# A change to a kernel

A Trainium2 kernel in Tile. Each change is traced through the code before it is run; then its result is given, and at the end why.

## The inputs

From the reference program:

~~~python
D_MODEL = 2048
BATCH = 1
SEQ = 1024
DEPTH = 1
D_MIX = D_MODEL
POOL_WIDTH = D_MIX // 2
SSM_WIDTH = D_MIX - POOL_WIDTH
POOL_WINDOWS = (2, 4, 8, 16)
N_POOL_GROUPS = len(POOL_WINDOWS)
POOL_GROUP = POOL_WIDTH // N_POOL_GROUPS
SSM_GROUP = 16
N_SSM_GROUPS = SSM_WIDTH // SSM_GROUP
SSM_STATE = 64
PLE_DIM = 256
EPS = 1e-6
DT_MIN = 1e-3
DT_MAX = 1e-1
A_RE_MAX = -1e-4
kernel_name = "hybrid_pool_s5_parallel_heads"
_drawn_inputs = setup_inputs
def setup_inputs(seed: int = 0) -> dict:
    key = jax.random.key(seed)
    ks = jax.random.split(key, 20)
    f32 = jnp.float32
    n = lambda k, shape, s: jax.random.normal(k, shape, f32) * s
    x = jax.random.normal(ks[0], (BATCH, SEQ, D_MODEL), f32)
    p = jax.random.normal(ks[1], (DEPTH, BATCH, SEQ, PLE_DIM), f32)
    norm_gain = 1.0 + n(ks[2], (DEPTH, D_MODEL), 0.02)
    w_in = n(ks[3], (DEPTH, D_MODEL, 2 * D_MIX), D_MODEL ** -0.5)
    w_pool = n(ks[4], (DEPTH, N_POOL_GROUPS, POOL_GROUP, POOL_GROUP), POOL_GROUP ** -0.5)
    pool_scale = 1.0 + n(ks[5], (DEPTH, POOL_WIDTH), 0.02)
    a_re = -0.5 + n(ks[6], (DEPTH, N_SSM_GROUPS, SSM_STATE), 0.01)
    a_im = (math.pi * jnp.arange(SSM_STATE, dtype=f32))[None, None, :] + n(
        ks[7], (DEPTH, N_SSM_GROUPS, SSM_STATE), 0.01)
    log_dt = jax.random.uniform(ks[8], (DEPTH, N_SSM_GROUPS), f32,
                                math.log(DT_MIN), math.log(DT_MAX))
    b_scale = (2.0 * SSM_GROUP) ** -0.5
    b_re = n(ks[9], (DEPTH, N_SSM_GROUPS, SSM_STATE, SSM_GROUP), b_scale)
    b_im = n(ks[10], (DEPTH, N_SSM_GROUPS, SSM_STATE, SSM_GROUP), b_scale)
    c_scale = SSM_STATE ** -0.5
    c_re = n(ks[11], (DEPTH, N_SSM_GROUPS, SSM_GROUP, SSM_STATE), c_scale)
    c_im = n(ks[12], (DEPTH, N_SSM_GROUPS, SSM_GROUP, SSM_STATE), c_scale)
    d_skip = n(ks[13], (DEPTH, SSM_WIDTH), 1.0)
    w_glu = n(ks[14], (DEPTH, SSM_WIDTH, 2 * SSM_WIDTH), SSM_WIDTH ** -0.5)
    w_out = n(ks[15], (DEPTH, D_MIX, D_MODEL), D_MIX ** -0.5)
    w_ple = n(ks[16], (DEPTH, PLE_DIM, D_MODEL), PLE_DIM ** -0.5)
    w_ple_gate = n(ks[17], (DEPTH, D_MODEL, D_MODEL), D_MODEL ** -0.5)
    final_gain = 1.0 + n(ks[18], (D_MODEL,), 0.02)
    return {"x": x, "p": p, "norm_gain": norm_gain, "w_in": w_in, "w_pool": w_pool,
            "pool_scale": pool_scale, "a_re": a_re, "a_im": a_im, "log_dt": log_dt,
            "b_re": b_re, "b_im": b_im, "c_re": c_re, "c_im": c_im, "d_skip": d_skip,
            "w_glu": w_glu, "w_out": w_out, "w_ple": w_ple, "w_ple_gate": w_ple_gate,
            "final_gain": final_gain}
def setup_inputs(seed=0):
    import zlib
    import numpy as np
    out = dict(_drawn_inputs(seed))
    spreads = {}
    factors = {'norm_gain': 5.666,
     'pool_scale': 22.026,
     'a_re': 64.0,
     'a_im': 41.92,
     'log_dt': 42.184,
     'b_re': 58.896,
     'b_im': 58.88,
     'c_re': 59.28,
     'c_im': 58.264,
     'final_gain': 8.054,
     'p': 7.946,
     'w_ple': 7.938,
     'w_ple_gate': 8.0}
    for name, (base, spread) in spreads.items():
        noise = np.random.default_rng([zlib.crc32(name.encode()), seed]).standard_normal(out[name].shape)
        drawn = base * np.exp(spread * noise) if base else spread * noise
        out[name] = __import__('jax').numpy.asarray(drawn.astype(out[name].dtype))
    for name, factor in factors.items():
        out[name] = (out[name] * factor).astype(out[name].dtype)
    return out
~~~

## The kernel

This version passes the check below. Parts that the changes do not touch are left out, as marked.

~~~python
from contextlib import ExitStack
import concourse.bass as bass
import concourse.tile as tile
from concourse import mybir
from concourse._compat import with_exitstack
from concourse.masks import make_identity
F32 = mybir.dt.float32
F32R = mybir.dt.float32r
I32 = mybir.dt.int32
AF = mybir.ActivationFunctionType
ALU = mybir.AluOpType
PSUM = bass.MemoryType.PSUM
DRAM = bass.MemoryType.DRAM
P = 128
L = 1024
HT = 512
D = 2048
KD = D // P
W = 1024
KW = W // P
G = 64
N = 64
C = 16
T = 8
NC = L // T
EPS = 1e-6
A_RE_MAX = -1e-4
MAGIC = 12582912.0
NAW = 4
LW = 1
S0 = 40
X0, X1, X2 = 4, 6, 12
NW = 6
@with_exitstack
def hybrid_trunk(ctx: ExitStack, tc: tile.TileContext, x, p, norm_gain, w_in, w_pool, pool_scale,
                 a_re, a_im, log_dt, b_re, b_im, c_re, c_im, d_skip, w_glu, w_out, w_ple,
                 w_ple_gate, final_gain, out):
    nc = tc.nc
    sp = nc.sync
    dve = nc.vector
    act = nc.scalar
    pool = nc.gpsimd
    pe = nc.tensor
    x = x[0]
    p = p[0, 0]
# ... lines 46 to 48 left out
    w_glu = w_glu[0].rearrange("(k p) c -> p k c", p=P)
    w_out = w_out[0].rearrange("(k p) c -> p k c", p=P)
    w_ple = w_ple[0].rearrange("(k p) c -> p k c", p=P)
    w_ple_gate = w_ple_gate[0].rearrange("(k p) c -> p k c", p=P)
    cst = ctx.enter_context(tc.tile_pool(name="cst", bufs=1))
    s_p = ctx.enter_context(tc.tile_pool(name="s_p", bufs=32))
    q_p = ctx.enter_context(tc.tile_pool(name="q_p", bufs=2))
    r_p = ctx.enter_context(tc.tile_pool(name="r_p", bufs=3))
    w_p = ctx.enter_context(tc.tile_pool(name="w_p", bufs=NW))
    st_p = ctx.enter_context(tc.tile_pool(name="st_p", bufs=11))
    mm_p = ctx.enter_context(tc.tile_pool(name="mm_p", bufs=4, space=PSUM))
    aux_p = ctx.enter_context(tc.tile_pool(name="aux_p", bufs=4, space=PSUM))
    dr = ctx.enter_context(tc.tile_pool(name="dr", bufs=1, space=DRAM))
    ctx.enter_context(tc.manual_schedule())
    xT_d = dr.tile([D, L], F32, name="xT_d")
    u_d = dr.tile([W, T, NC], F32, name="u_d")
    g_d = dr.tile([W, T, NC], F32, name="g_d")
    sg_d = dr.tile([W, L], F32, name="sg_d")
    pg_d = dr.tile([W, L], F32, name="pg_d")
    ya_d = dr.tile([W, L], F32, name="ya_d")
    h_d = dr.tile([D, L], F32, name="h_d")
    B_d = dr.tile([P, G, P], F32, name="B_d")
    L_d = dr.tile([P, G, P], F32, name="L_d")
    K_d = dr.tile([G * C * P + P], F32, name="K_d")
    def st(dt=F32, shape=(P, HT), name="st"):
        return st_p.tile(list(shape), dt, tag="st", name=name)
    def slot(name):
        return s_p.tile([P, 2, HT], F32R, tag="S", name=name)
    def aux(name="aux"):
        return aux_p.tile([P, HT], F32, tag="aux", name=name)
    def f(ap):
        return ap.bitcast(F32)
    def tt(eng, o, a, b, op):
        eng.tensor_tensor(out=o, in0=a, in1=b, op=op)
    def ts(eng, o, a, s1, op0, s2=None, op1=None):
        if op1 is None:
            eng.tensor_scalar(out=o, in0=a, scalar1=s1, scalar2=None, op0=op0)
        else:
            eng.tensor_scalar(out=o, in0=a, scalar1=s1, scalar2=s2, op0=op0, op1=op1)
    def stt(o, a, s, b, op0, op1):
        dve.scalar_tensor_tensor(out=o, in0=a, scalar=s, in1=b, op0=op0, op1=op1)
    ident = cst.tile([P, P], F32, name="ident")
    make_identity(nc, ident)
    ones = cst.tile([P, P], F32, name="ones")
    dve.memset(ones, 1.0)
    inv = cst.tile([P, 16], F32, name="inv")
    for i in range(16):
        pool.memset(inv[:, i:i + 1], 1.0 / (i + 1))
    sgn = cst.tile([P, 2], F32, name="sgn")
# ... lines 98 to 101 left out
    mhalf = cst.tile([P, 4], F32, name="mhalf")
    pool.memset(mhalf, -0.5)
    AR = cst.tile([P, 64], F32, name="AR")
    AI = cst.tile([P, 64], F32, name="AI")
    AR2 = cst.tile([P, 64], F32, name="AR2")
    AI2 = cst.tile([P, 64], F32, name="AI2")
    tA = cst.tile([P, 64], F32, name="tA")
    tB = cst.tile([P, 64], F32, name="tB")
    dT = cst.tile([64, 16], F32, name="dT")
    same = cst.tile([64, C], F32, name="same")
    parT = cst.tile([P, 24], F32, name="parT")
    mask = cst.tile([P, T], F32, name="mask")
# ... lines 114 to 117 left out
    rstd = cst.tile([P, L], F32, tag="rs", name="rstd")
    ssq = cst.tile([P, 2, 4, 9], F32, name="ssq")
    rs4 = cst.tile([P, 2, 4], F32, name="rs4")
    chunks = []
    steps = []
    def chunk(ap, nk):
        chunks.append({"ap": ap, "nk": nk, "raw": None, "last": None})
        return len(chunks) - 1
    def step(ch, kk, mats, pre=(), post=()):
        chunks[ch]["last"] = len(steps)
        steps.append({"ch": ch, "kk": kk, "mats": mats, "pre": list(pre), "post": list(post),
                      "w": None, "nw": 1, "dur": 1.28 * len(mats)})
    def wide_step(ch, mats, post=()):
        if ch is not None:
            chunks[ch]["last"] = len(steps)
        steps.append({"ch": ch, "kk": None, "mats": mats, "pre": [], "post": list(post),
                      "w": None, "nw": 0 if ch is None else 2, "dur": 0.64 * len(mats)})
    acts = {}
    banks = {}
    bg = []
    clock = [0.0, 0.0]
    late = []
    def store(o, i, n=1):
        late.append([n, o, i])
    def emit_stores(every=False):
        for e in list(late):
            e[0] -= 1
            if e[0] < 0 or every:
                late.remove(e)
                sp.dma_start(out=e[1], in_=e[2])
    def load(c):
        ch = chunks[c]
        ch["raw"] = r_p.tile([P, 4, P], F32, tag="raw", name="raw")
        o = ch["raw"][:, 0:ch["nk"]]
        if len(ch["ap"].shape) == 2:
            o = o.rearrange("p a c -> p (a c)")
        sp.dma_start(out=o, in_=ch["ap"])
    def split(s):
        sd = steps[s]
        if sd["ch"] is None:
            return
        if sd["kk"] is None:
            raw = chunks[sd["ch"]]["raw"].rearrange("p a c -> p (a c)")
            sd["w"] = split_wide(raw)
            return
        raw = chunks[sd["ch"]]["raw"][:, sd["kk"]:sd["kk"] + 2]
        w = w_p.tile([P, 2, 2, P], F32R, tag="w", name="w")
        act.copy(out=w[:, 0], in_=raw)
        tt(dve, w[:, 1], raw, f(w[:, 0]), ALU.subtract)
        sd["w"] = w
    def split_wide(raw):
        hi, lo = (w_p.tile([P, 2, 2, P], F32R, tag="w", name="w").rearrange(
            "p a b c -> p (a b c)") for _ in range(2))
        act.copy(out=hi, in_=raw)
        tt(dve, lo, raw, f(hi), ALU.subtract)
        return hi, lo
    def run_mats(s):
        sd = steps[s]
        w = sd["w"]
        if sd["kk"] is None:
            for key, new, ak, cols, wk, start, stop, *part in sd["mats"]:
                part = part[0] if part else slice(0, HT)
                if start:
                    banks[key] = new()
                hi, lo = w or acts[wk]
                a = acts[ak]
                for j, (ai, b) in enumerate(((0, hi), (0, lo), (1, hi))):
                    pe.matmul(out=banks[key][:, part], lhsT=a[:, ai, cols], rhs=b[:, part],
                              start=start and j == 0, stop=stop and j == 2)
            return
        for key, ks, start, stop in sd["mats"]:
            if start:
                banks[key] = mm_p.tile([P, HT], F32, tag="mm", name="mm")
        for i in range(2):
            for j, (wi, ai) in enumerate(((0, 0), (0, 1), (1, 0))):
                for key, ks, start, stop in sd["mats"]:
                    a = acts[ks[i]]
                    pe.matmul(out=banks[key], lhsT=w[:, wi, i], rhs=a[:, ai],
                              start=start and i == 0 and j == 0, stop=stop and i == 1 and j == 2)
    SA = 4
    state = {"split": 0, "load": 0}
    def emit_loads():
        while state["load"] < len(chunks):
            c = state["load"]
            if c >= 3 and chunks[c - 3]["last"] >= state["split"]:
                return
            load(c)
            state["load"] += 1
    def emit(s):
        emit_loads()
        emit_stores()
        while (state["split"] <= min(s + SA, len(steps) - 1)
               and sum(d["nw"] for d in steps[s:state["split"] + 1]) <= NW):
            ch = steps[state["split"]]["ch"]
            if ch is not None and ch >= state["load"]:
                emit_loads()
                if ch >= state["load"]:
                    break
            split(state["split"])
            state["split"] += 1
        sd = steps[s]
        for fn in sd["pre"]:
            fn()
        while clock[1] <= clock[0]:
# ... lines 222 to 225 left out
        run_mats(s)
        clock[0] += sd["dur"]
        for fn in sd["post"]:
            fn()
        sd["w"] = None
    def block(wap, ks, halves, akey, bkey, post):
        n = len(ks)
        for c0 in range(0, n, 4):
            nk = min(4, n - c0)
            ch = chunk(wap[:, c0:c0 + nk], nk)
            for kk in range(0, nk, 2):
                k = c0 + kk
                mats = [((bkey, h), [(akey(ks[k + i]), h) for i in range(2)], k == 0, k + 2 == n)
                        for h in halves]
                last = k + 2 == n
                step(ch, kk, mats, post=[(lambda h=h: post(h)) for h in halves] if last else ())
    xq = {}
    def x_load(h, j, half=None):
        def ld(o, c, n):
            sp.dma_start(out=o, in_=x[h * HT:(h + 1) * HT, c:c + n].rearrange(
                "(t q) c -> q t c", q=P))
        if h and j == 7:
            xq[h, j] = [st(name="xl").rearrange("p (t c) -> p t c", t=4) for _ in range(2)]
            for d in range(2):
                ld(xq[h, j][d], j * 256 + d * P, P)
            return
        if h:
            t = s_p.tile([P, 4, 256], F32, tag="S", name="xs")
        else:
            if j % 4 == 0 and not half:
                xq["t"] = q_p.tile([P, 4, 4, 256], F32, tag="Q", name="xq")
            t = xq["t"][:, j % 4]
        xq[h, j] = [t[:, :, 0:P], t[:, :, P:]]
        xq["w", h, j] = t
        if half is None:
            ld(t, j * 256, 256)
        else:
            ld(xq[h, j][half], j * 256 + half * P, P)
    def x_proc(h, j, ds=(0, 1)):
        for d in ds:
            xr = xq[h, j][d]
            k = 2 * j + d
            b = aux()
            for i in range(4):
                pe.transpose(b[:, i * P:(i + 1) * P], xr[:, i], ident)
            xt = st(name="xt")
            act.copy(out=xt, in_=b)
            sl = slot("hn")
            acts[("hn", k), h] = sl
            ts(dve, sl[:, 0], xt, parT[:, k:k + 1], ALU.mult)
            stt(sl[:, 1], xt, parT[:, k:k + 1], f(sl[:, 0]), ALU.mult, ALU.subtract)
            store(xT_d[k * P:(k + 1) * P, h * HT:(h + 1) * HT], xt, 2)
    def x_sq(h, j):
        junk = st(name="junk")
        xr = xq.pop((h, j))
        if h and j == 7:
            for i in range(4):
                for d in range(2):
                    act.activation(out=junk[:, 0:P], in_=xr[d][:, i], func=AF.Square,
                                   accum_out=ssq[:, h, i, j + d:j + d + 1])
            return
        w = xq.pop(("w", h, j))
        for i in range(4):
            act.activation(out=junk[:, 0:256], in_=w[:, i], func=AF.Square,
                           accum_out=ssq[:, h, i, j:j + 1])
    def x_rstd_a(h):
        dve.tensor_reduce(out=rs4[:, h], in_=ssq[:, h, :, 0:8 + h], axis=mybir.AxisListType.X, op=ALU.add)
        ts(dve, rs4[:, h], rs4[:, h], 1.0 / D, ALU.mult, EPS, ALU.add)
        tt(pool, rs4[:, h], rs4[:, h], mhalf, ALU.pow)
    def x_rstd_d(h):
        dg = st(name="dg")
        for i in range(4):
            ts(dve, dg[:, i * P:(i + 1) * P], ident, rs4[:, h, i:i + 1], ALU.mult)
        xq["dg", h] = dg
    def x_rstd_b(h):
        b = aux()
        dg = xq.pop(("dg", h))
        for i in range(4):
            pe.matmul(out=b[:, i * P:(i + 1) * P], lhsT=ones, rhs=dg[:, i * P:(i + 1) * P],
                      start=True, stop=True)
        act.copy(out=rstd[:, h * HT:(h + 1) * HT], in_=b)
    def rs(h):
        return rstd[:, h * HT:(h + 1) * HT]
    def u_post(mb):
        def post(h):
            o = st(name="u")
            b = banks.pop((("u", mb), h))
            tt(dve, o.rearrange("p (t k) -> p k t", t=T), b.rearrange("p (k t) -> p k t", t=T),
               rs(h).rearrange("p (k t) -> p k t", t=T), ALU.mult)
            store(u_d[mb * P:(mb + 1) * P, :, h * 64:(h + 1) * 64],
                  o.rearrange("p (t k) -> p t k", t=T))
        return post
    held = []
    def gate_post(nm, mb, dst):
        def post(h):
            b = banks.pop(((nm, mb), h))
            tt(dve, b, b, rs(h), ALU.mult)
            s = st(name="gs")
            act.activation(out=s, in_=b, func=AF.Sigmoid)
            held.append((s, b))
            if h:
                for i in range(2):
                    s, b = held.pop(0)
                    tt(dve, s, s, b, ALU.mult)
                    store(dst[mb * P:(mb + 1) * P, i * HT:(i + 1) * HT], s, 2)
        return post
    def hn_key(k):
        return ("hn", k)
    ALLK = list(range(KD))
    def in_cols(col):
        return w_in[:, :, col * P:(col + 1) * P]
    def u_raw(mb):
        o = xq["u", mb] = st(name="u")
        dve.tensor_copy(out=o.rearrange("p (t k) -> p k t", t=T),
                        in_=banks.pop((("u", mb), 0)).rearrange("p (k t) -> p k t", t=T))
    def u_scale(mb):
        o = xq.pop(("u", mb))
        ov = o.rearrange("p (t k) -> p t k", t=T)
        tt(dve, ov, ov, rs(0).rearrange("p (k t) -> p t k", t=T), ALU.mult)
        store(u_d[mb * P:(mb + 1) * P, :, 0:64], ov)
    NH = 4
# ... lines 347 to 363 left out
    for (h, j), at in first.items():
        at = max(1, at - X1)
# ... lines 366 to 371 left out
        at = first[h, 7] - 4
# ... lines 373 to 375 left out
    for mb in range(NH):
        steps[max(first[1, 0], first[0, 7] - X1 + 8) + mb]["pre"].append(lambda mb=mb: u_scale(mb))
    for mb in range(NH, KW):
        block(in_cols(16 + mb), ALLK, (0, 1), hn_key, ("u", mb), u_post(mb))
    pr = {}
    def wait(n):
        for _ in range(n):
            yield
    def both(*gens):
        gens = list(gens)
        while gens:
            gens = [g for g in gens if next(g, "end") != "end"]
            yield
    def ss_prep():
        qa = q_p.tile([P, 4096], F32, tag="Q", name="qa")
        qb = q_p.tile([P, 4096], F32, tag="Q", name="qb")
        PR = qa[:, 0:576].rearrange("p (i g) -> p i g", i=9)
        PI = qa[:, 576:1152].rearrange("p (i g) -> p i g", i=9)
# ... lines 394 to 405 left out
        sp.dma_start(out=tmp[:, 0], in_=log_dt[0].partition_broadcast(P))
        nb = qb[0:64, 0:2048].rearrange("g (q c) -> g q c", c=C)
        for r, src in enumerate((b_re, b_im)):
# ... lines 409 to 503 left out
        def bc(v):
            return v.unsqueeze(2).to_broadcast([P, G, C])
# ... lines 506 to 514 left out
    def bc4(v, g0):
        return v[:, g0:g0 + 4].unsqueeze(2).to_broadcast([P, 4, T, C])
    def pw(v, g0, i0):
        return v[:, i0:i0 + T, g0:g0 + 4].rearrange("p i g -> p g i").unsqueeze(3).to_broadcast(
            [P, 4, T, C])
# ... lines 520 to 545 left out
        sp.dma_start(out=K_d[G * C * P:].unsqueeze(0), in_=z[0:1, 0:P])
# ... lines 547 to 576 left out
        parts, bank = None, None
# ... lines 578 to 627 left out
    V = {}
    def u_rows(dst, g0):
        sp.dma_start(out=dst.rearrange("p (g k) -> p g k", g=4),
                     in_=u_d.rearrange("(g c) t k -> (c t) g k", c=C)[:, g0:g0 + 4])
    def ss_v():
        for i in range(2):
            V[i] = q_p.tile([P, 64, 64], F32, tag="Q", name="V")
        tiles = {}
        def ld(g0):
            if g0 < G:
                bt = st(name="vb")
                ut = st(name="vu")
                sp.dma_start(out=bt.rearrange("p (g m) -> p g m", g=4), in_=B_d[:, g0:g0 + 4])
                u_rows(ut, g0)
                tiles[g0] = bt, ut
# ... lines 643 to 646 left out
        for g0 in range(0, G, 4):
# ... lines 648 to 665 left out
            yield
    def cmul(eng, cur, prev, ar, ai, t1, t2):
        tt(eng, t1, prev, ar, ALU.mult)
        n = len(prev.shape)
        a, b = ("p (r c) -> p r c", 1) if n == 2 else ("p k (r c) -> p k r c", 2)
        sw = prev.rearrange(a, r=2)
        sw = sw[:, ::-1] if n == 2 else sw[:, :, ::-1]
        tt(eng, t2.rearrange(a, r=2), sw, ai.rearrange(a, r=2), ALU.mult)
        tt(eng, cur, cur, t1, ALU.add)
        tt(eng, cur, cur, t2, ALU.add)
    def bulk(eng, cur, prev):
        n = cur.shape[1]
        t1 = st(name="t1")[:, 0:n * 64].rearrange("p (k c) -> p k c", c=64)
        t2 = st(name="t2")[:, 0:n * 64].rearrange("p (k c) -> p k c", c=64)
        cmul(eng, cur, prev, AR.unsqueeze(1).to_broadcast([P, n, 64]),
             AI.unsqueeze(1).to_broadcast([P, n, 64]), t1, t2)
# ... lines 682 to 705 left out
        tiles = {}
        def ld(g0):
            if g0 >= G:
                return
            ttl, ut, lt = (st(name=nm) for nm in ("yt", "yu", "yl"))
            kr = K_d[g0 * C * P:]
            sp.dma_start(out=ttl.rearrange("p (g m) -> p g m", g=4),
                         in_=bass.AP(tensor=kr.tensor, offset=kr.offset,
                                     ap=[[C, P], [C * P, 4], [1, P]]))
            u_rows(ut, g0)
            sp.dma_start(out=lt.rearrange("p (g m) -> p g m", g=4), in_=L_d[:, g0:g0 + 4])
            tiles[g0] = [lt, ttl, ut]
        def mask_t(g0):
            if g0 >= G:
                return
            tm = st(name="ytm")
            tt(pool, tm.rearrange("p (g c i) -> p g i c", g=4, i=T),
               tiles[g0][1].rearrange("p (g i c) -> p g i c", g=4, i=T),
               mask.unsqueeze(1).unsqueeze(3).to_broadcast([P, 4, T, C]), ALU.mult)
            tiles[g0][1] = tm
# ... lines 726 to 778 left out
    def ssm():
        yield from ss_prep()
        yield from both(ss_b(), ss_l())
        yield
        yield from ss_v()
        yield from ss_scan()
        yield from ss_y()
    steps[S0]["pre"].append(lambda: bg.append(ssm()))
    for mb in range(KW):
        block(in_cols(24 + mb), ALLK, (0, 1), hn_key, ("sg", mb), gate_post("sg", mb, sg_d))
    for mb in range(KW):
        block(in_cols(8 + mb), ALLK, (0, 1), hn_key, ("pg", mb), gate_post("pg", mb, pg_d))
    pw_t = {}
    def pool_start(gi):
        pw_t["f", gi] = q_p.tile([P, 4, L], F32, tag="Q", name="pf")
    def v_post(mb):
        def post(h):
            if ("f", mb // 2) not in pw_t:
                pool_start(mb // 2)
            b = banks.pop((("pi", mb), h))
            v = pw_t["f", mb // 2][:, mb % 2, h * HT:(h + 1) * HT]
            tt(dve, v, b, rs(h), ALU.mult)
        return post
    def pool_win(gi, m):
# ... lines 803 to 805 left out
        src = v
# ... lines 807 to 825 left out
        if m == 0:
            pw_t["r", gi] = q_p.tile([P, 2, 2, L], F32R, tag="Q", name="pd")
# ... lines 828 to 835 left out
    def pg_load(mb):
        for h in range(2):
            pgt[mb, h] = st(name="pgt")
            sp.dma_start(out=pgt[mb, h], in_=pg_d[mb * P:(mb + 1) * P, h * HT:(h + 1) * HT])
    def ya_post(mb):
        def post(h):
            b = banks.pop((("pm", mb), h))
            g = pgt.pop((mb, h))
            stt(g, b, parT[:, 16 + mb:17 + mb], g, ALU.mult, ALU.mult)
            store(ya_d[mb * P:(mb + 1) * P, h * HT:(h + 1) * HT], g)
        return post
    def in_block(mb, halves=(0, 1)):
        block(in_cols(mb), ALLK, halves, hn_key, ("pi", mb), v_post(mb))
        if 1 in halves:
            steps[-1]["post"].append(lambda: bg.append(pool_win(mb // 2, mb % 2)))
    def pool_mm(gi):
        for m in range(2):
            mb = 2 * gi + m
            s0 = len(steps)
            wv = w_pool[gi].rearrange("(k q) c -> q k c", q=P)[:, :, m * P:(m + 1) * P]
            block(wv, [2 * gi, 2 * gi + 1], (0, 1), lambda k: ("pd", k), ("pm", mb), ya_post(mb))
            steps[s0 - 1]["pre"].append(lambda mb=mb: pg_load(mb))
    in_block(6)
    in_block(7)
# ... lines 860 to 867 left out
    pool_mm(0)
    i_last0 = len(steps)
    in_block(2, (1,))
    in_block(3, (1,))
    i_last1 = len(steps)
    ygt = {}
    def gT_load(ct, h):
        t = st(name="gt")
        sp.dma_start(out=t.rearrange("p (t k) -> p t k", t=T),
                     in_=g_d[ct * P:(ct + 1) * P, :, h * 64:(h + 1) * 64])
        ygt[ct, h] = t
    def gT_split(ct, h):
        t = ygt.pop((ct, h)).rearrange("p (t k) -> p t k", t=T)[:, ::-1]
        sl = slot("g")
        acts[("g", ct), h] = sl
        hi = sl[:, 0].rearrange("p (k t) -> p t k", t=T)
        lo = sl[:, 1].rearrange("p (k t) -> p t k", t=T)
        act.copy(out=hi, in_=t)
        tt(dve, lo, t, f(hi), ALU.subtract)
    def glu_post_b(j):
        def post(h):
            b = banks.pop((("gb", j), h))
            s = st(name="sb")
            act.activation(out=s, in_=b, func=AF.Sigmoid)
            tt(pool, s, s, ygt.pop(("sg", j, h)), ALU.mult)
            ygt["s", j, h] = s
        return post
    def glu_post_a(j):
        def post(h):
            a = banks.pop((("ga", j), h))
            s = ygt.pop(("s", j, h))
            tt(dve, s, a, s, ALU.mult)
            sl = slot("yb")
            acts[("yb", j), h] = sl
            act.copy(out=sl[:, 0], in_=s)
            tt(dve, sl[:, 1], s, f(sl[:, 0]), ALU.subtract)
        return post
    def sg_load(j, h):
        ygt["sg", j, h] = st(name="sgt")
        sp.dma_start(out=ygt["sg", j, h], in_=sg_d[j * P:(j + 1) * P, h * HT:(h + 1) * HT])
    GK = list(range(KW))
    def glu(j, halves):
        s0 = len(steps)
        block(w_glu[:, :, W + j * P:W + (j + 1) * P], GK, halves, lambda k: ("g", k), ("gb", j),
              glu_post_b(j))
        block(w_glu[:, :, j * P:(j + 1) * P], GK, halves, lambda k: ("g", k), ("ga", j),
              glu_post_a(j))
        for h in halves:
            steps[s0]["pre"].append(lambda h=h: sg_load(j, h))
    i_glu = len(steps)
    glu(0, (0,))
    glu(1, (0,))
    pool_mm(1)
    i_glu1 = len(steps)
    glu(0, (1,))
    glu(1, (1,))
    i_glu2 = len(steps)
    for j in range(2, KW):
        glu(j, (0, 1))
    for i in range(2 * KW):
        at = i_last0 - 8 + 3 * i // 2
        steps[at]["pre"].append(lambda i=i: gT_load(i % KW, i // KW))
        steps[max(at + 3, i_last0 + i)]["pre"].append(lambda i=i: gT_split(i % KW, i // KW))
    yat = {}
    def ya_load(ct, h):
        yat[ct, h] = st(name="yat")
        sp.dma_start(out=yat[ct, h], in_=ya_d[ct * P:(ct + 1) * P, h * HT:(h + 1) * HT])
    def ya_split(ct, h):
        t = yat.pop((ct, h))
        if h == 0:
            if ct % 4 == 0:
                yat["q", ct // 4] = q_p.tile([P, 4, 2, HT], F32R, tag="Q", name="yaq")
            sl = yat["q", ct // 4][:, ct % 4]
        else:
            sl = slot("ya")
        acts[("ya", ct), h] = sl
        act.copy(out=sl[:, 0], in_=t)
        tt(dve, sl[:, 1], t, f(sl[:, 0]), ALU.subtract)
    for ct in range(KW):
        steps[i_glu2 + 8 + 2 * ct]["pre"].append(lambda ct=ct: ya_load(ct, 0))
        steps[i_glu2 + 10 + 2 * ct]["pre"].append(lambda ct=ct: ya_split(ct, 0))
    xtl = {}
    def xt_load(mb, h):
        xtl[mb, h] = st(name="xtl")
        sp.dma_start(out=xtl[mb, h], in_=xT_d[mb * P:(mb + 1) * P, h * HT:(h + 1) * HT])
    def h_post(mb):
        def post(h):
            b = banks.pop((("h", mb), h))
            t = xtl.pop((mb, h))
            tt(dve, t, b, t, ALU.add)
            store(h_d[mb * P:(mb + 1) * P, h * HT:(h + 1) * HT], t)
        return post
    YK = [("ya", k) for k in range(KW)] + [("yb", k) for k in range(KW)]
    def o_block(mb, halves):
        block(w_out[:, :, mb * P:(mb + 1) * P], YK, halves, lambda k: k, ("h", mb), h_post(mb))
        for h in halves:
            steps[-3]["pre"].append(lambda h=h: xt_load(mb, h))
    i_c = len(steps)
    for h in range(2):
        for mb in range(3):
            o_block(mb, (h,))
    for ct in range(KW):
        steps[i_c + 2 * ct]["pre"].append(lambda ct=ct: ya_load(ct, 1))
        steps[i_c + 2 * ct + 2]["pre"].append(lambda ct=ct: ya_split(ct, 1))
    for mb in range(3, KD - 3):
        o_block(mb, (0, 1))
    i_c2 = len(steps)
    for h in range(2):
        for mb in range(KD - 3, KD):
            o_block(mb, (h,))
    i_d = len(steps)
    hl = {}
    def h_load(k, h):
        hl[k, h] = st(name="hl")
        sp.dma_start(out=hl[k, h], in_=h_d[k * P:(k + 1) * P, h * HT:(h + 1) * HT])
    def h_split(k, h):
        t = hl.pop((k, h))
        sl = slot("h")
        acts[("h", k), h] = sl
        act.copy(out=sl[:, 0], in_=t)
        tt(dve, sl[:, 1], t, f(sl[:, 0]), ALU.subtract)
    def p_load(k, h):
        hl["p", k, h] = st(name="pl")
        sp.dma_start(out=hl["p", k, h].rearrange("q (t c) -> q t c", t=4),
                     in_=p[h * HT:(h + 1) * HT, k * P:(k + 1) * P].rearrange(
                         "(t q) c -> q t c", q=P))
    def p_proc(k, h):
        t = hl.pop(("p", k, h))
        b = aux()
        for i in range(4):
            pe.transpose(b[:, i * P:(i + 1) * P], t[:, i * P:(i + 1) * P], ident)
        sl = slot("p")
        acts[("p", k), h] = sl
        act.copy(out=sl[:, 0], in_=b)
        tt(dve, sl[:, 1], b, f(sl[:, 0]), ALU.subtract)
    fin = {}
    o4 = cst.tile([P, 2, 4], F32, name="o4")
    CG = 4
    GW = D // CG
    def fg_load():
        t = cst.tile([P, L], F32, tag="rs", name="fg")
        sp.dma_start(out=t, in_=final_gain[0:L].partition_broadcast(P))
        fin["fg"] = [t[:, 0:GW], t[:, GW:]] + [st(name="fg") for _ in range(2)]
        for i in range(2):
            sp.dma_start(out=fin["fg"][2 + i],
                         in_=final_gain[L + i * GW:L + (i + 1) * GW].partition_broadcast(P))
    def nat(h, tb):
        return fin["nat", h][tb // 2][:, tb % 2]
    def hs_pre(k, h):
        hs = st(name="hs")
        a = acts[("h", k), h]
        tt(pool, hs, f(a[:, 0]), f(a[:, 1]), ALU.add)
        fin["hs", k, h] = hs
    def back(k, h):
        if k == 0:
            fin["nat", h] = [q_p.tile([P, 2, D], F32, tag="Q", name="nat") for _ in range(2)]
        hs = fin.pop(("hs", k, h))
        if k % 4 == 0:
            fin["b"] = [aux("bk") for _ in range(4)]
        for tb in range(4):
            pe.transpose(fin["b"][tb][:, (k % 4) * P:(k % 4 + 1) * P],
                         hs[:, tb * P:(tb + 1) * P], ident)
    def back_copy(cg, h):
        for tb in range(4):
            o = nat(h, tb)[:, cg * GW:(cg + 1) * GW]
            if tb % 2:
                dve.tensor_copy(out=o, in_=fin["b"][tb])
            else:
                act.copy(out=o, in_=fin["b"][tb])
        del fin["b"]
    def sig(cg, h, tb, part=slice(0, HT)):
        if part.start == 0:
            fin["s", tb] = st(name="sig")
        b = banks.pop(("dg", cg, h, tb, part.start))
        act.activation(out=fin["s", tb][:, part], in_=b[:, part], func=AF.Sigmoid)
    def join(cg, h, tb, part=slice(0, HT)):
        s = fin["s", tb][:, part]
        tt(dve, s, banks["dp", cg, h, tb][:, part], s, ALU.mult)
        o = nat(h, tb)[:, cg * GW + part.start:cg * GW + part.stop]
        tt(dve, o, s, o, ALU.add)
    def squares(cg, h, tb):
        o = nat(h, tb)[:, cg * GW:(cg + 1) * GW]
        act.activation(out=fin.pop(("s", tb)), in_=o, func=AF.Square,
                       accum_out=ssq[:, h, tb, cg:cg + 1])
        if not (h and cg == CG - 1):
            tt(pool, o, o, fin["fg"][cg], ALU.mult)
    def norm(h, tb):
        r = o4[:, h, tb:tb + 1]
        dve.tensor_reduce(out=r, in_=ssq[:, h, tb, 0:CG], axis=mybir.AxisListType.X, op=ALU.add)
        ts(dve, r, r, 1.0 / D, ALU.mult, EPS, ALU.add)
        tt(pool, r, r, mhalf[:, 0:1], ALU.pow)
        return r
    def final(h):
        for tb in range(4):
            r = norm(h, tb)
            for j in range(2):
                o = nat(h, tb)[:, j * 1024:(j + 1) * 1024]
                if j:
                    act.activation(out=o, in_=o, func=AF.Identity, scale=r)
                else:
                    ts(dve, o, o, r, ALU.mult)
            store(out[h * HT + tb * P:h * HT + (tb + 1) * P], nat(h, tb))
            yield
    def last(tb):
        n = nat(1, tb)
        r = norm(1, tb)
        o = n[:, 3 * GW:]
        stt(o, o, r, fin["fg"][3], ALU.mult, ALU.mult)
        act.activation(out=n[:, 0:2 * GW], in_=n[:, 0:2 * GW], func=AF.Identity, scale=r)
        o = n[:, 2 * GW:3 * GW]
        ts(dve, o, o, r, ALU.mult)
        sp.dma_start(out=out[HT + tb * P:HT + (tb + 1) * P], in_=n)
    def last_part(i):
        part = slice(i * 256, (i + 1) * 256)
# ... lines 1082 to 1092 left out
        stt(r, ssq[:, 1, 3, 4:5], 1.0 / D, r, ALU.mult, ALU.add)
        tt(pool, r, r, mhalf[:, 0:1], ALU.pow)
        for c in (2, 0, 1, 3):
            o = n[:, c * GW:(c + 1) * GW]
            if c == 2:
                ts(dve, o, o, r, ALU.mult)
            elif c == 3:
                stt(o, o, r, fin["fg"][3], ALU.mult, ALU.mult)
            else:
                act.activation(out=o, in_=o, func=AF.Identity, scale=r)
            sp.dma_start(out=out[L - P:, c * GW:(c + 1) * GW], in_=o)
    def wide(cg, h):
        return w_ple_gate[:, :, cg * GW:(cg + 1) * GW]
    def tok(tb):
        return slice(tb * P, (tb + 1) * P)
    def mm():
        return mm_p.tile([P, HT], F32, tag="mm", name="mm")
    def embed(cg, h):
        for k in range(2):
            wide_step(chunk(w_ple[:, k, cg * GW:(cg + 1) * GW], 4),
                      [(("dp", cg, h, tb), aux, (("p", k), h), tok(tb), None, k == 0, k == 1)
                       for tb in range(4)])
    for h in range(2):
        for cg in range(CG):
            s0 = len(steps)
            if h and cg == CG - 1:
                break
            for k in range(KD):
                wide_step(chunk(w_ple_gate[:, k, cg * GW:(cg + 1) * GW], 4),
                          [(("dg", cg, h, tb, 0), mm, (("h", k), h), tok(tb), None, k == 0,
                            k == KD - 1) for tb in range(4)],
                          post=[lambda tb=tb, cg=cg, h=h: sig(cg, h, tb) for tb in range(4)]
                          if k == KD - 1 else ())
            embed(cg, h)
            steps[-1]["post"].extend([lambda tb=tb, cg=cg, h=h: join(cg, h, tb)
                                      for tb in range(4)])
            at = s0 + (9 if h and cg == 0 else 2)
            for i in range(4):
                k = 4 * cg + i
                steps[at + i]["pre"].append(lambda k=k, h=h: hs_pre(k, h))
                steps[at + i + 1]["pre"].append(lambda k=k, h=h: back(k, h))
            steps[at + 5]["pre"].append(lambda cg=cg, h=h: back_copy(cg, h))
    i_e = len(steps)
    cg = CG - 1
    for tb in range(4):
        for part in ([slice(0, HT)] if tb < 3 else [slice(0, 256), slice(256, HT)]):
            for c0 in range(0, KD, 4):
                wide_step(None, [(("dg", cg, 1, tb, part.start), mm, (("h", c0 + i), 1), tok(tb),
                                  ("wl", c0 + i), c0 + i == 0, c0 + i == KD - 1, part)
                                 for i in range(4)])
            if tb == 3:
                steps[-1]["post"].append(lambda i=part.start // 256: last_part(i))
            else:
                steps[-1]["post"].append(lambda tb=tb: sig(cg, 1, tb))
                if tb:
                    steps[-1]["post"].extend([lambda tb=tb: join(cg, 1, tb),
                                              lambda tb=tb: squares(cg, 1, tb),
                                              lambda tb=tb: last(tb)])
        if tb == 0:
            embed(cg, 1)
            steps[-1]["post"].extend([lambda: join(cg, 1, 0), lambda: squares(cg, 1, 0),
                                      lambda: last(0)])
    for i in range(4):
        k = 4 * cg + i
# ... lines 1157 to 1159 left out
    for n in range(2 * CG - 1):
        for tb in range(4):
            steps[i_d + 18 * (n + 1) + tb // 2]["pre"].append(
                lambda n=n, tb=tb: squares(n % CG, n // CG, tb))
    wl = {}
    def wl_load(k):
        wl[k] = st(name="wlr")
        sp.dma_start(out=wl[k], in_=w_ple_gate[:, k, cg * GW:])
    def wl_split(k):
        raw = wl.pop(k)
        if k < 14:
            sl = slot("wl")
            hi, lo = sl[:, 0], sl[:, 1]
        elif k == 14:
            hi, lo = st(F32R, name="wlh"), st(F32R, name="wll")
        else:
            acts["wl", k] = split_wide(raw)
            return
        acts["wl", k] = hi, lo
        act.copy(out=hi, in_=raw)
        tt(dve, lo, raw, f(hi), ALU.subtract)
    i_d1 = i_d + 18 * CG
    for k in range(KD):
        at = i_d1 + 2 + 3 * k if k < 14 else i_d1 + 48 + 2 * (k - 14)
        steps[at]["pre"].append(lambda k=k: wl_load(k))
        steps[min(at + 3, i_e) if k < 15 else i_e]["pre"].append(lambda k=k: wl_split(k))
    steps[i_d + 6]["pre"].append(fg_load)
    steps[i_d1 + 2]["pre"].append(lambda: bg.append(final(0)))
    for k in range(2):
        steps[i_c2 + 4 * k]["pre"].append(lambda k=k: p_load(k, 0))
        steps[i_c2 + 4 * k + 3]["pre"].append(lambda k=k: p_proc(k, 0))
    for k in range(KD):
        at = i_c2 + 8 + k if k < 6 else i_c2 + 24 + 1 + k
        steps[at]["pre"].append(lambda k=k: h_load(k, 0))
        steps[at + 3]["pre"].append(lambda k=k: h_split(k, 0))
    for k in range(2):
        steps[i_d1 - 12 + 2 * k]["pre"].append(lambda k=k: p_load(k, 1))
        steps[i_d1 - 9 + 2 * k]["pre"].append(lambda k=k: p_proc(k, 1))
    for k in range(KD):
        at = i_d + 10 + 3 * k if k < 14 else i_d1 - 13 + (k - 14) * 2
        steps[at]["pre"].append(lambda k=k: h_load(k, 1))
        steps[at + 2]["pre"].append(lambda k=k: h_split(k, 1))
    par = st(name="par")[0:16, 0:P]
    psc = st(name="psc")[0:8, 0:P]
    dsk = st(name="dsk")[0:16, 0:64]
    x_load(0, 0, 0)
    load(0)
    sp.dma_start(out=par, in_=norm_gain[0].rearrange("(k p) -> k p", p=P))
    x_load(0, 0, 1)
    state["load"] = 1
    emit_loads()
    x_load(0, 1)
    sp.dma_start(out=dsk, in_=d_skip[0].rearrange("(k p) -> k p", p=64))
    sp.dma_start(out=psc, in_=pool_scale[0].rearrange("(k p) -> k p", p=P))
    for j in range(2, X0):
        x_load(0, j)
    b0 = aux()
    pe.transpose(b0[:, 0:16], par, ident[0:16, 0:16])
    dve.tensor_copy(out=parT[:, 0:16], in_=b0[:, 0:16])
    x_proc(0, 0, (0,))
# ... lines 1220 to 1222 left out
    def rest():
        b0 = aux()
        pe.transpose(b0[:, 0:8], psc, ident[0:8, 0:8])
        pe.transpose(b0[:, 8:16], mk, ident[0:T, 0:T])
        dve.tensor_copy(out=parT[:, 16:24], in_=b0[:, 0:8])
        dve.tensor_copy(out=mask, in_=b0[:, 8:16])
        b1 = aux()
        pe.transpose(b1[0:64, 0:16], dsk, ident[0:16, 0:16])
        dve.tensor_copy(out=dT, in_=b1[0:64, 0:16])
        dve.tensor_reduce(out=same, in_=ident[0:64, 0:64].rearrange("p (g c) -> p c g", c=C),
                          axis=mybir.AxisListType.X, op=ALU.add)
    steps[8]["pre"].append(rest)
    for s in range(len(steps)):
        emit(s)
    assert not bg, "state-space work left over"
    emit_stores(True)
_INS = ["x", "p", "norm_gain", "w_in", "w_pool", "pool_scale", "a_re", "a_im", "log_dt", "b_re",
        "b_im", "c_re", "c_im", "d_skip", "w_glu", "w_out", "w_ple", "w_ple_gate", "final_gain"]
_OUTS = [((1, 1024, 2048), "float32")]
def kernel(**inputs):
# ... lines 1243 to 1249 left out
    for name in _INS:
        a = _np.ascontiguousarray(inputs[name])
        arrays[f"in_{name}_dram"] = a
        args.append(nc.dram_tensor(f"in_{name}_dram", a.shape, _mybir.dt.from_np(a.dtype),
                                   kind="ExternalInput").ap())
    for i, (shape, dtype) in enumerate(_OUTS):
        dt = _mybir.dt.from_np(_np.dtype(dtype))
        args.append(nc.dram_tensor(f"out_{i}_dram", shape, dt, kind="ExternalOutput").ap())
# ... lines 1258 to 1263 left out
~~~

## The check

Each version is built for the chip and then run in the instruction-level simulator with its race detector on. The run must end, and the outputs must be finite and agree with the reference within bounds. A version can fail by a data race, a semaphore race, a deadlock, NaN or inf, wrong values, a read of memory that it has not written, or a refusal by the build. The simulator fills memory that was never written with NaN and refuses most reads of bytes that still belong to an earlier tile. Tile gives a tile its slot at its first write; tiles of one tag take their slots in the order in which the code first writes them, while other ready work may be reordered; a deadlock over slots is found when the kernel is built.

## Change 1, to the kernel above

~~~diff
--- before.py
+++ after.py
@@ -66,6 +66,8 @@
     sg_d = dr.tile([W, L], F32, name="sg_d")
     pg_d = dr.tile([W, L], F32, name="pg_d")
     ya_d = dr.tile([W, L], F32, name="ya_d")
+    yb_d = dr.tile([W, L], F32, name="yb_d")
+    cm_d = dr.tile([2, 4, 4 * P, HT], F32, name="cm_d")
     h_d = dr.tile([D, L], F32, name="h_d")
     B_d = dr.tile([P, G, P], F32, name="B_d")
     L_d = dr.tile([P, G, P], F32, name="L_d")
@@ -154,7 +156,15 @@
         sp.dma_start(out=o, in_=ch["ap"])
     def split(s):
         sd = steps[s]
-        if sd["ch"] is None:
+        if sd["ch"] is None and sd["kk"] is None:
+            return
+        if sd["kk"] == "s":
+            src = sd["src"]()
+            w = [w_p.tile([P, 2, 2, P], F32R, tag="w", name="w").rearrange(
+                "p a b c -> p (a b) c") for _ in range(2)]
+            act.copy(out=w[0], in_=src)
+            tt(dve, w[1], src, f(w[0]), ALU.subtract)
+            sd["w"] = w
             return
         if sd["kk"] is None:
             raw = chunks[sd["ch"]]["raw"].rearrange("p a c -> p (a c)")
@@ -174,6 +184,18 @@
     def run_mats(s):
         sd = steps[s]
         w = sd["w"]
+        if sd["kk"] == "s":
+            key, new, slab, prod, stop = sd["mats"]
+            if new:
+                banks[key] = new()
+            n = 0
+            for kp in range(4):
+                a = acts[slab, prod, kp]
+                for wi, ai in ((0, 0), (0, 1), (1, 0)):
+                    pe.matmul(out=banks[key], lhsT=w[wi][:, kp], rhs=a[:, ai],
+                              start=bool(new) and n == 0, stop=n == 11, skip_group_check=True)
+                    n += 1
+            return
         if sd["kk"] is None:
             for key, new, ak, cols, wk, start, stop, *part in sd["mats"]:
                 part = part[0] if part else slice(0, HT)
@@ -239,6 +261,79 @@
                         for h in halves]
                 last = k + 2 == n
                 step(ch, kk, mats, post=[(lambda h=h: post(h)) for h in halves] if last else ())
+    def mm():
+        return mm_p.tile([P, HT], F32, tag="mm", name="mm")
+    PRODS = ("11", "12", "s2", "s3", "s1", "s4", "22")
+    def unit_load(u, w, ks, c1, c2):
+        u["raw"] = q_p.tile([P, 2, 4, 2, 256], F32, tag="Q", name="wq")
+        for kh in range(2):
+            k0 = ks + 4 * kh
+            if c2 == c1 + 256:
+                sp.dma_start(out=u["raw"][:, kh].rearrange("p k n c -> p k (n c)"),
+                             in_=w[:, k0:k0 + 4, c1:c1 + 512])
+            else:
+                for n, c in enumerate((c1, c2)):
+                    sp.dma_start(out=u["raw"][:, kh, :, n], in_=w[:, k0:k0 + 4, c:c + 256])
+    def unit(u, name, slab, post):
+        def quad(kh, n):
+            return u["raw"][:, kh, :, n]
+        def sums(i):
+            if i == 2:
+                u["t3"] = s_p.tile([P, 4, 256], F32, tag="S", name="t3")
+                tt(dve, u["t3"], quad(1, 1), quad(0, 1), ALU.subtract)
+            elif i == 3:
+                tt(dve, quad(0, 1), quad(0, 1), quad(0, 0), ALU.subtract)
+            elif i == 4:
+                tt(dve, quad(0, 0), quad(0, 0), u["t3"], ALU.add)
+            elif i == 8:
+                tt(dve, quad(1, 0), quad(1, 0), quad(0, 0), ALU.subtract)
+        wq = {"11": lambda: quad(0, 0), "12": lambda: quad(1, 0), "s2": lambda: quad(0, 0),
+              "s3": lambda: u["t3"], "s1": lambda: quad(0, 1), "s4": lambda: quad(1, 1),
+              "22": lambda: quad(1, 0)}
+        bank = {"11": "a", "12": "f", "s2": "a", "s3": "e", "s1": "a", "s4": "a", "22": "e"}
+        new = {"11": mm, "12": mm, "s3": aux}
+        s0 = len(steps)
+        for i, prod in enumerate(PRODS):
+            for b in range(2):
+                def src(prod=prod, b=b, i=2 * i + b):
+                    sums(i)
+                    return wq[prod]()[:, :, b * P:(b + 1) * P]
+                steps.append({"ch": None, "kk": "s", "src": src, "pre": [], "w": None, "nw": 2,
+                              "mats": ((name, bank[prod], b), new.get(prod), slab, prod, None),
+                              "post": [lambda prod=prod, b=b: post(prod, b)], "dur": 2.72})
+        return s0
+    cmt = {}
+    def pair(src, i, h):
+        return src[i * P:(i + 1) * P, h * HT:(h + 1) * HT]
+    def sums_load(j, src, kp, pr_):
+        q = [s_p.tile([P, 2, HT], F32, tag="S", name="cq") for _ in range(2)]
+        cmt["q", j, kp] = q
+        for h in range(2):
+            for i in range(2):
+                sp.dma_start(out=q[h][:, i], in_=pair(src, pr_[i], h))
+    def sums_make(j, kp):
+        q = cmt.pop(("q", j, kp))
+        a11, a12, a21, a22 = q[0][:, 0], q[0][:, 1], q[1][:, 0], q[1][:, 1]
+        s1 = st(name="cs")
+        tt(dve, s1, a21, a22, ALU.add)
+        tt(dve, a21, a11, a21, ALU.subtract)
+        tt(dve, a11, s1, a11, ALU.subtract)
+        tt(dve, a12, a12, a11, ALU.subtract)
+        for i, t in enumerate((s1, a11, a21, a12)):
+            store(cm_d[j, i, kp * P:(kp + 1) * P], t, 2)
+    def comb_load(j, src, prod, kp, pr_):
+        t = cmt[j, prod, kp] = st(name="ct")
+        if prod[0] == "s":
+            i = cm_d[j, int(prod[1]) - 1, kp * P:(kp + 1) * P]
+        else:
+            i = pair(src, pr_[int(prod[1]) - 1], int(prod[0]) - 1)
+        sp.dma_start(out=t, in_=i)
+    def comb_split(slab, j, prod, kp):
+        t = cmt.pop((j, prod, kp))
+        sl = slot("cb")
+        acts[slab, prod, kp] = sl
+        act.copy(out=sl[:, 0], in_=t)
+        tt(dve, sl[:, 1], t, f(sl[:, 0]), ALU.subtract)
     xq = {}
     def x_load(h, j, half=None):
         def ld(o, c, n):
@@ -897,10 +992,7 @@
             a = banks.pop((("ga", j), h))
             s = ygt.pop(("s", j, h))
             tt(dve, s, a, s, ALU.mult)
-            sl = slot("yb")
-            acts[("yb", j), h] = sl
-            act.copy(out=sl[:, 0], in_=s)
-            tt(dve, sl[:, 1], s, f(sl[:, 0]), ALU.subtract)
+            store(pair(yb_d, j, h), s)
         return post
     def sg_load(j, h):
         ygt["sg", j, h] = st(name="sgt")
@@ -928,54 +1020,58 @@
         at = i_last0 - 8 + 3 * i // 2
         steps[at]["pre"].append(lambda i=i: gT_load(i % KW, i // KW))
         steps[max(at + 3, i_last0 + i)]["pre"].append(lambda i=i: gT_split(i % KW, i // KW))
-    yat = {}
-    def ya_load(ct, h):
-        yat[ct, h] = st(name="yat")
-        sp.dma_start(out=yat[ct, h], in_=ya_d[ct * P:(ct + 1) * P, h * HT:(h + 1) * HT])
-    def ya_split(ct, h):
-        t = yat.pop((ct, h))
-        if h == 0:
-            if ct % 4 == 0:
-                yat["q", ct // 4] = q_p.tile([P, 4, 2, HT], F32R, tag="Q", name="yaq")
-            sl = yat["q", ct // 4][:, ct % 4]
-        else:
-            sl = slot("ya")
-        acts[("ya", ct), h] = sl
-        act.copy(out=sl[:, 0], in_=t)
-        tt(dve, sl[:, 1], t, f(sl[:, 0]), ALU.subtract)
-    for ct in range(KW):
-        steps[i_glu2 + 8 + 2 * ct]["pre"].append(lambda ct=ct: ya_load(ct, 0))
-        steps[i_glu2 + 10 + 2 * ct]["pre"].append(lambda ct=ct: ya_split(ct, 0))
     xtl = {}
-    def xt_load(mb, h):
+    def xt_load(src, mb, h):
         xtl[mb, h] = st(name="xtl")
-        sp.dma_start(out=xtl[mb, h], in_=xT_d[mb * P:(mb + 1) * P, h * HT:(h + 1) * HT])
-    def h_post(mb):
-        def post(h):
-            b = banks.pop((("h", mb), h))
-            t = xtl.pop((mb, h))
-            tt(dve, t, b, t, ALU.add)
-            store(h_d[mb * P:(mb + 1) * P, h * HT:(h + 1) * HT], t)
+        sp.dma_start(out=xtl[mb, h], in_=pair(src, mb, h))
+    def o_post(n, cg):
+        def post(prod, b):
+            name = ("o", n, cg)
+            for which, c, h, last in {"11": (("a", 0, 0, 0),), "12": (("f", 0, 0, 1),),
+                                      "s2": (("a", 0, 1, 0),), "s3": (("e", 1, 1, 0),),
+                                      "s1": (("a", 1, 1, 1),), "s4": (("a", 1, 0, 1),),
+                                      "22": (("e", 0, 1, 1),)}[prod]:
+                mb = 4 * cg + 2 * c + b
+                t = xtl[mb, h]
+                tt(dve, t, banks[name, which, b], t, ALU.add)
+                if last:
+                    store(pair(h_d, mb, h), t)
+                    del xtl[mb, h]
         return post
-    YK = [("ya", k) for k in range(KW)] + [("yb", k) for k in range(KW)]
-    def o_block(mb, halves):
-        block(w_out[:, :, mb * P:(mb + 1) * P], YK, halves, lambda k: k, ("h", mb), h_post(mb))
-        for h in halves:
-            steps[-3]["pre"].append(lambda h=h: xt_load(mb, h))
-    i_c = len(steps)
-    for h in range(2):
-        for mb in range(3):
-            o_block(mb, (h,))
-    for ct in range(KW):
-        steps[i_c + 2 * ct]["pre"].append(lambda ct=ct: ya_load(ct, 1))
-        steps[i_c + 2 * ct + 2]["pre"].append(lambda ct=ct: ya_split(ct, 1))
-    for mb in range(3, KD - 3):
-        o_block(mb, (0, 1))
-    i_c2 = len(steps)
-    for h in range(2):
-        for mb in range(KD - 3, KD):
-            o_block(mb, (h,))
+    units = []
+    for n in range(2):
+        for cg in range(4):
+            u = {}
+            s0 = unit(u, ("o", n, cg), ("y", n), o_post(n, cg))
+            units.append((u, s0))
+            for at, c, h in ((0, 0, 0), (4, 0, 1), (6, 1, 1), (10, 1, 0)):
+                for b in range(2):
+                    i = max(s0 + at + b - 3, units[0][1] - 2)
+                    steps[i]["pre"].append(lambda mb=4 * cg + 2 * c + b, h=h, n=n: xt_load(
+                        h_d if n else xT_d, mb, h))
+    i_c = units[0][1]
     i_d = len(steps)
+    for i, (u, s0) in enumerate(units):
+        at = i_c - 10 if i == 0 else units[i - 1][1] + 2
+        steps[at]["pre"].append(lambda u=u, i=i: unit_load(
+            u, w_out, 8 * (i // 4), 512 * (i % 4), 512 * (i % 4) + 256))
+    prs = [[(kp, kp + 4) for kp in range(4)]] * 2
+    for j, src in ((0, ya_d), (1, yb_d)):
+        for kp in range(4):
+            at = i_glu2 + 4 + 5 * kp if j == 0 else units[kp // 2][1] + 5 + 5 * (kp % 2) + 4 * (
+                kp // 2)
+            steps[at]["pre"].append(lambda j=j, src=src, kp=kp: sums_load(j, src, kp, prs[j][kp]))
+            steps[at + 3]["pre"].append(lambda j=j, kp=kp: sums_make(j, kp))
+        for i, prod in enumerate(PRODS):
+            for kp in range(4):
+                if j == 0:
+                    at = i_glu2 + 30 + 4 * i + kp if i < 4 else i_c + (4 * (i - 4) + kp) // 2
+                else:
+                    at = units[3][1] + 2 * i + 2 + kp // 2
+                steps[at - 2]["pre"].append(lambda j=j, src=src, prod=prod, kp=kp: comb_load(
+                    j, src, prod, kp, prs[j][kp]))
+                steps[at]["pre"].append(lambda j=j, prod=prod, kp=kp: comb_split(
+                    ("y", j), j, prod, kp))
     hl = {}
     def h_load(k, h):
         hl[k, h] = st(name="hl")
@@ -1105,8 +1201,6 @@
         return w_ple_gate[:, :, cg * GW:(cg + 1) * GW]
     def tok(tb):
         return slice(tb * P, (tb + 1) * P)
-    def mm():
-        return mm_p.tile([P, HT], F32, tag="mm", name="mm")
     def embed(cg, h):
         for k in range(2):
             wide_step(chunk(w_ple[:, k, cg * GW:(cg + 1) * GW], 4),
@@ -1185,13 +1279,14 @@
         steps[min(at + 3, i_e) if k < 15 else i_e]["pre"].append(lambda k=k: wl_split(k))
     steps[i_d + 6]["pre"].append(fg_load)
     steps[i_d1 + 2]["pre"].append(lambda: bg.append(final(0)))
+    u7 = units[7][1]
     for k in range(2):
-        steps[i_c2 + 4 * k]["pre"].append(lambda k=k: p_load(k, 0))
-        steps[i_c2 + 4 * k + 3]["pre"].append(lambda k=k: p_proc(k, 0))
+        steps[u7 - 4 + k]["pre"].append(lambda k=k: p_load(k, 0))
+        steps[u7 + 2 + k]["pre"].append(lambda k=k: p_proc(k, 0))
     for k in range(KD):
-        at = i_c2 + 8 + k if k < 6 else i_c2 + 24 + 1 + k
-        steps[at]["pre"].append(lambda k=k: h_load(k, 0))
-        steps[at + 3]["pre"].append(lambda k=k: h_split(k, 0))
+        at = u7 + 5 + 2 * k // 3 if k < 12 else i_d + 1 + k - 12
+        steps[at - 3 if k < 12 else at]["pre"].append(lambda k=k: h_load(k, 0))
+        steps[at if k < 12 else at + 3]["pre"].append(lambda k=k: h_split(k, 0))
     for k in range(2):
         steps[i_d1 - 12 + 2 * k]["pre"].append(lambda k=k: p_load(k, 1))
         steps[i_d1 - 9 + 2 * k]["pre"].append(lambda k=k: p_proc(k, 1))
~~~

### Trace

1. The hunks in order:
- DRAM tiles `yb_d` [1024,1024] and `cm_d` [2,4,512,512].
- `split` and `run_mats` gain a kind `"s"`: two `w` tiles, 12 matmuls per step, partial sums kept in a bank.
- `unit_load`/`unit`: a 16 KiB Q tile `wq`, an S tile `t3`, 14 steps with `nw` 2.
- `sums_load`/`sums_make`: two S tiles `cq`, one st tile, four stores to `cm_d`. `comb_load`/`comb_split`: st tile `ct`, S slot `cb`.
- `glu_post_a` stores to `yb_d` and no longer makes `yb` slots.
- Eight units replace `o_block`, and `h_d` is added to across n=0 and n=1.
- `mm` moves up; the p and h loads move to times around `u7`.

2. Is the algebra right? The left factor is A[h,k], since `q[h][:, i]` is token half h and row half i. `sums_make` gives S1=A21+A22, S3=A11-A21, S2=S1-A11, S4=A12-S2, stored in the order s1, s2, s3, s4, as `int(prod[1]) - 1` expects. Weights: i=2 makes T3=W22-W12, i=3 T1=W12-W11, i=4 W11+T3=T2, i=8 W21-T2=-T4. Each in-place change follows the last read of the old value: W11 is read at i=0,1 and 3 and changed at 4; W21 is read at 2,3 and changed at 8. `o_post` gives C11=P1+P2, C21=U2+(P7-P4), C22=P7+U4, C12=U4+P3. This matches Winograd's form.

3. PSUM: is reading bank `a` in mid-accumulation legal? The Trainium skill's PSUM page allows a synchronised read there. Only the first matmul has `start`, and each bank is its own tile, so no other group clears its bits. Banks a0, a1, f0, f1 fill the four mm slots; the next unit's a0 comes after this unit's s4 at step 10. `e` takes two of four aux slots. This closes.

4. Splits run ahead: within a unit `nw` sums to 6, so emit(s) splits up to s+2. `unit_load` for unit i is in the pre of step 2 of unit i-1, 12 steps before s0. Two Q slots: wq of i-2 has its last split before that point. `w`: three steps times two is six. No fault.

5. DRAM writers: `yb_d` rows are stored by `glu_post_a`, whose last post is at i_c-1, with the store two emits later. The first j=1 `sums_load` is at units[0]+5, and the direct `comb_load`s come at units[3]. `cm_d` for j=0 is made by i_glu2+22 and stored by +25; s2 loads start at i_glu2+36. `h_d` of unit n=0 is stored well before the n=1 load four units later. Names and bytes agree.

6. st, 11 slots: in unit 3 the xtl tiles peak at 6 at step 8 (two each for C21, C22, C12), and `ct` holds 4, since splits precede loads in each pre list. That makes 10. It fits.

7. S, 32 slots, up to unit 1. Before i_c: 16 `g` plus 16 `cb`, 32. From i_c+5 on all 28 `cb` of `("y", 0)` are allocated (7 products times 4), and units 0 to 3 all read them, so none frees before unit 3. `t3` is first written in emit(s0), by split i=2, and last read by split i=7 in emit(s0+5).
- kp=0 loads at units[0]+5: 28+2=30.
- kp=1 loads at units[0]+10. The kp=0 stores, made at +8 with count 2, are emitted at +11. So 28+2+2=32, exactly full, with `t3` already gone.
- Unit 1's `t3` at units[0]+14: kp=0 freed, kp=1 still held until +16, giving 31.

8. S, kp=2 and 3. The line is `units[kp // 2][1] + 5 + 5 * (kp % 2) + 4 * (kp // 2)`. kp=2: units[1]+9, make at +12, stores emitted at +15, that is units[2]+1. kp=3: units[1]+14, that is units[2]+0. In emit(units[2]) the split loop comes first and writes `t3` of unit 2 (split of units[2]+2, i=2). Live then: 28 `cb`, 2 of kp=2, 1 `t3`, total 31. The pre then starts `sums_load` for kp=3, needing 2: the first tile takes slot 32, and `q[1]` needs a 33rd.

9. Can a slot free while that load waits? The kernel is under `manual_schedule`, and every load and store here is issued by `sp`.
- kp=2's tiles free only after their stores, emitted by `emit_stores` in emit(units[2]+1), behind the blocked load on the same queue.
- `t3` frees after split i=7, in emit(units[2]+5). Before it on DVE stands the post of step units[2]+4, `tt(dve, t, banks[name, which, b], t, ALU.add)` for s2, whose `xtl` tile is loaded in the pre of units[2]+1 (at=4, minus 3). That load is also behind the blocked one on `sp`.
- The `cb` slots need unit 3 to run, which needs the same DVE and SP work.
Each of the three kinds of holder waits on something queued behind the waiting DMA. It is a cycle unless ready stores may pass the blocked load, which the manual order does not suggest.

10. Later S use: unit 3's j=1 splits for product i come at 2i+2, after that product's old slots were last read, so they replace one for one. At u7+2 and +3 the p slots give 28+1+2 less the freed ones, and h splits from u7+5 find 8 slots released. Nothing further there.

11. Weighing: algebra, PSUM, DRAM order, Q, w and st hold. The one over-full pool is S at the start of unit 2, 33 live tiles for 32 slots, fixed by step numbers and independent of data. The left-out lines of `emit` concern the background generators, done with S tiles by then as far as is printed. The forecast is a slot deadlock found at the build.

Verdict before the run: it deadlocks (chance of passing: 12 in 100).

### Result

The version deadlocked.

~~~text
DeadlockException: Deadlock detected!
Tile cq_9726 (needed by I-9729, InstDMACopy from kernel.py::313) is waiting for a slot of tag 'S' of pool 's_p' (bufs=32); all of that tag's slots are held by cb_8667, cb_8687, cb_8715, cb_8739, cb_8761, cb_8781, cb_8809, cb_8831, cb_8856, cb_8876, cb_8904, cb_8928, cb_8950, cb_8970, cb_8999, cb_9016, cb_9079, cb_9082, cb_9112, cb_9115, cb_9146, cb_9149, cb_9176, cb_9179, cb_9207, cb_9210, cb_9231, cb_9234, cq_9618, cq_9619, cq_9725, t3_9719.
If the tiles on a line above must be live at the same time, raise bufs= for their tag or give some of them another tag.
  line 1353, in kernel: with _tile.TileContext(nc) as tc:
~~~

## Trying a fix

Step 8 found this fault: the 28 `cb`, `cq_9618` and `cq_9619` of kp=2, `t3_9719` and `cq_9725` fill 32 slots, and `cq_9726` is kp=3's second tile. The term `4 * (kp // 2)` places both loads too late; without it, kp=3's load precedes unit 2's `t3`.

~~~diff
--- before.py
+++ after.py
@@ -1059,6 +1059,5 @@
     for j, src in ((0, ya_d), (1, yb_d)):
         for kp in range(4):
-            at = i_glu2 + 4 + 5 * kp if j == 0 else units[kp // 2][1] + 5 + 5 * (kp % 2) + 4 * (
-                kp // 2)
+            at = i_glu2 + 4 + 5 * kp if j == 0 else units[kp // 2][1] + 5 + 5 * (kp % 2)
             steps[at]["pre"].append(lambda j=j, src=src, kp=kp: sums_load(j, src, kp, prs[j][kp]))
             steps[at + 3]["pre"].append(lambda j=j, kp=kp: sums_make(j, kp))
~~~

Loads move to units[1]+5 and +10, stores to +11 and +16. The live S tiles are 30 or 31 at +5, exactly 32 at +10 after `t3` has gone, and 31 when unit 2 writes `t3`. This repeats the pattern of units 0 and 1. In st, `cs` meets at most six `xtl` tiles. The main risk is a later fault that was hidden: at u7+8 six `xtl` and five `hl` tiles fill all 11 st slots exactly. Chance of passing: 77 in 100.

The patched version passed the check.

The pass confirms that moving kp=2 and kp=3 earlier clears the deadlock and that the feared st shortage at u7+8 does not stop the build; the patched version was not run on a chip. The patch cures the fault and keeps all of the change. It gives up slack, since units[1]+10 now fills all 32 slots. The j=0 line uses the same five-step spacing against six-step lives, but needed no mending.

## Why change 1 failed

The rule is in the message: a tile waits when every slot of its tag is held. A pair from `sums_load` lives six steps, three to `sums_make` and three until its delayed stores are emitted, so loads five steps apart overlap and need four slots. With 28 `cb` live, that leaves none for `t3`. Change 1 let the overlap of kp=2 and kp=3 fall at the start of unit 2, where `t3` is written. The patch keeps the spacing of five steps and moves that overlap to units[1]+10, between two `t3` tiles. Before the change the tag had neither these pairs nor `t3`.

On a chip. The build stops while the instructions are being ordered, so no program exists and nothing reaches a chip.

The trace in hindsight. Step 8 decided it: "the first tile takes slot 32, and `q[1]` needs a 33rd" matches the waiting tile and the list of holders. Its count and that of step 7 hold on recount.

Step 9 lists three kinds of holder and leaves out kp=3's own first tile, which waits on its partner. Its open doubt, "unless ready stores may pass the blocked load", is settled by the deadlock.

Step 11 rested on left-out lines of `emit` for the background work; the printed holders contain none of it. Its statement that S was the one over-full pool agrees with the pass of the patched version, which changes just the steps of `sums_load` and `sums_make` for kp=2 and kp=3.

To carry over. When a change adds short-lived tiles to a tag almost filled by long-lived ones, count the live tiles at each first write, keeping a tile live until its last use, which here for the `cq` tiles is their delayed store. Include tiles that run-ahead splits write before that step's loads.
